# A change to a kernel

A Trainium2 kernel in raw Bass. Each change is traced through the code before it is run; then its result is given, and at the end why.

## The inputs

From the reference program:

~~~python
D_MODEL = 1024
BATCH = 1
SEQ = 512
DEPTH = 1
N_META = 16
HEAD_DIM = 64
N_Q_HEADS = D_MODEL // HEAD_DIM
N_KV_HEADS = N_Q_HEADS // 4
Q_PER_KV = N_Q_HEADS // N_KV_HEADS
WINDOW = 128
BLOCK = 128
ATTN_WIDTH = N_Q_HEADS * HEAD_DIM
KV_WIDTH = N_KV_HEADS * HEAD_DIM
SSM_GROUP = 16
SSM_WIDTH = D_MODEL // 2
SSM_GROUPS = SSM_WIDTH // SSM_GROUP
SSM_STATE = 64
D_FF = ((8 * D_MODEL // 3 + 255) // 256) * 256
NORM_EPS = 1e-6
NEG_INF = -1e30
SPLITS = [ATTN_WIDTH, ATTN_WIDTH + KV_WIDTH, ATTN_WIDTH + 2 * KV_WIDTH,
          ATTN_WIDTH + 2 * KV_WIDTH + SSM_WIDTH,
          ATTN_WIDTH + 2 * KV_WIDTH + SSM_WIDTH + D_MODEL]
IN_WIDTH = SPLITS[-1] + D_MODEL
DEPTH_2 = 2
CHUNK = 64
Q_BLOCK = 128
PLE_DIM = 256
MLA_HEADS = 16
MLA_Q_LORA = D_MODEL // 2
MLA_KV_LORA = D_MODEL // 4
MLA_NOPE = 128
MLA_ROPE = 64
MLA_V = 128
ROPE_THETA = 10000.0
GLA_HEADS = 4
GLA_QK = D_MODEL // 2
GLA_VD = D_MODEL
GLA_DK = GLA_QK // GLA_HEADS
GLA_DV = GLA_VD // GLA_HEADS
def setup_inputs(seed=0):
    out = dict(first_inputs(seed))
    for name, value in second_inputs(seed + 1).items():
        if name != "x":
            out[name + "_2"] = value
    return out
def setup_inputs(seed=0):
    import zlib
    import numpy as np
    out = dict(_drawn_inputs(seed))
    spreads = {}
    factors = {'ffn1_norm': 7.078,
     'mix_norm': 8.0,
     'attn_sinks': 8.0,
     'ssm_a_re': 64.0,
     'ssm_a_im': 3.994,
     'ssm_log_step': 4.087,
     'ssm_b_re': 5.618,
     'ssm_b_im': 5.635,
     'ssm_c_re': 5.594,
     'ssm_c_im': 5.57,
     'ffn2_norm': 8.0,
     'final_norm': 3.138,
     'mla_q_norm_2': 8.0,
     'mla_kv_norm_2': 8.0,
     'mla_w_uq_2': 3.306,
     'mla_w_uk_2': 3.645,
     'gla_b_a_2': 6.144,
     'gla_o_norm_2': 40.145,
     'ln1_g_2': 4.588,
     'ln1_b_2': 4.424,
     'ln2_g_2': 4.331,
     'ln2_b_2': 4.477,
     'ffn_conv_b_2': 8.0,
     'ple_b_gate_2': 64.0}
    for name, (base, spread) in spreads.items():
        noise = np.random.default_rng([zlib.crc32(name.encode()), seed]).standard_normal(out[name].shape)
        drawn = base * np.exp(spread * noise) if base else spread * noise
        out[name] = __import__('jax').numpy.asarray(drawn.astype(out[name].dtype))
    for name, factor in factors.items():
        out[name] = (out[name] * factor).astype(out[name].dtype)
    return out
~~~

## The kernel

This version passes the check below. Parts that the changes do not touch are left out, as marked.

~~~python
from contextlib import ExitStack
import concourse.bass as bass
from concourse import mybir
F32 = mybir.dt.float32
F32R = mybir.dt.float32r
I32 = mybir.dt.int32
ALU = mybir.AluOpType
ACT = mybir.ActivationFunctionType
AX = mybir.AxisListType.X
MUL, ADD, SUB = ALU.mult, ALU.add, ALU.subtract
BASE = 16640
TOP = 229344
# ... lines 13 to 18 left out
H1 = [(0, 264), (264, 264)]
# ... lines 20 to 25 left out
ALPHA = 4 ** 0.25
# ... lines 27 to 43 left out
    def up(self, *keys):
        self.n += self.step
        for k in keys:
            self.at[k] = self.n
        return self.sem, self.step
    def wait_ge(self, e, key):
        if e is COUNTING:
            return
        value = self.n if key is NOW else self.at[key]
        if value > self.seen:
            self.seen = value
            e.wait_ge(self.sem, value)
# ... lines 56 to 78 left out
class Banks:
    def __init__(self, n):
        self.of, self.freed = {}, {}
# ... lines 82 to 85 left out
    def limit(self, n, i=0):
        self.n, self.i = n, i
    def take(self, e, key, b=None):
        if b is None:
            while self.i in self.kept:
                self.i = (self.i + 1) % self.n
            b = self.i
            self.i = (self.i + 1) % self.n
        old = self.holds[b]
        if old is not None and e is not COUNTING:
            self.freed[old].wait_ge(e, ("bank", old))
        self.holds[b] = key
        self.of[key] = b
        return b
    def free(self, tally, key, *keys):
        held = key if isinstance(key, list) else [key]
        for k in held:
            self.freed[k] = tally
        return tally.up(*(("bank", k) for k in held), *keys)
# ... lines 105 to 121 left out
def weight_plan(A):
# ... lines 123 to 128 left out
        for g0, g1 in GROUPS:
# ... lines 130 to 155 left out
    ffn("f1", A["ffn2_w1"][0], "f3", A["ffn2_w3"][0], "f2", A["ffn2_w2"][0], 0)
# ... lines 157 to 171 left out
        up = A["ffn_w_up_2"][i]
# ... lines 173 to 185 left out
    while i < len(plan):
        group = {"f1": 2, "c1": 2, "gs": 3}.get(plan[i][0], 1)
# ... lines 188 to 190 left out
    for n, c in order:
        name, _, kc, _, cuts = plan[n]
# ... lines 193 to 207 left out
def program(nc, A, out):
    with ExitStack() as ctx:
        tallies = []
        def tally(name, step=1):
            tallies.append(Tally(ctx.enter_context(nc.semaphore(name)), step))
            return tallies[-1]
        def landing(name):
            return tally(name, 16)
        s_mm = tally("s_mm")
        s_whi, s_hi, s_fn, s_cp = (tally(n) for n in ("s_whi", "s_hi", "s_fn", "s_cp"))
# ... lines 218 to 224 stand in the diff
        d_mm = [landing(f"d_mm{i}") for i in range(3)]
        d_up, d_ub = ([landing(f"{n}{i}") for i in range(4)] for n in ("d_up", "d_ub"))
        d_yq, d_yl = ([landing(f"{n}{i}") for i in range(4)] for n in ("d_yq", "d_yl"))
        d_snk, d_pr, d_pc, d_inv = (landing(n) for n in ("d_snk", "d_pr", "d_pc", "d_inv"))
        d_prow, d_wa, d_wa2 = landing("d_prow"), landing("d_wa"), landing("d_wa2")
        d_out = [landing(f"d_out{i}") for i in range(3)]
        m = Sbuf(nc, BASE)
        raw = [m(f"raw{i}", [128, RAWCAP]) for i in range(NRAW)]
        uh, ul = m("uh", [128, RING], F32R), m("ul", [128, RING], F32R)
        ident = m("ident", [128, 128])
        ones = m("ones", [128, 128])
        cv = m("cv", [128, 512])
        misc = m("misc", [128, 16])
# ... lines 238 to 243 left out
        psum = ctx.enter_context(nc.psum_tensor("ps", [128, 8, 512], F32))
        bk = Banks(8)
        m1 = Sbuf(nc, PH)
        H = m1("H", [128, 8, T1])
        XH = m1("XH", [128, 8, T1], F32R)
        XL = m1("XL", [128, 8, T1], F32R)
# ... lines 250 to 259 left out
        end_f = m2.at
        m3 = Sbuf(nc, R1)
        xin = m3("xin", [128, 4, 1024])
        mid = R1 + NH * 4 * T1
        m5 = Sbuf(nc, R1 + 8 * 4 * T1)
        crow = m5("crow", [128, 2, 4, 128])
        arow = m5("arow", [32, 2, 2, 64])
        aT = m5("aT", [128, 2, 32])
        assert m5.at <= mid
# ... lines 269 to 274 stand in the diff
        sA1, sA2 = m5("sA1", [128, 32, 16]), m5("sA2", [128, 32, 16])
        assert m5.at <= end_f
        mbg = Sbuf(nc, end_f)
        bgA, bgB = mbg("bgA", [128, 576]), mbg("bgB", [128, 576])
        bgC = mbg("bgC", [128, 528])
        assert mbg.at <= PAR
        st = Sbuf(nc, mbg.at - 2112)("st", [128, 16, 32])
        mst = Sbuf(nc, mbg.at - 2112 - 2304)
        st2, sti = mst("st2", [128, 8, 32]), mst("sti", [128, 32], I32)
# ... lines 284 to 320 left out
        invr, cqv = misc[:, 5:6], misc[:, 8:12]
# ... lines 322 to 371 left out
        scr_y = nc.dram_tensor("scr_y", (4, 128, 8, 66), F32, kind="Internal").ap()
        EPS6, EPS5, SGN, NSGN = (misc[:, i:i + 1] for i in (0, 1, 2, 4))
        one = ones[:, 0:1]
        vbase = {}
        vparts = [[] for _ in range(4)]
        def rows(name, ap, tile, r0, n):
            vbase[name] = 128 * tile + r0
            vparts[tile].append((r0, n, ap))
            return r0 + n
# ... lines 381 to 388 stand in the diff
        r0 = 0
        for name, n in (("mla_q_norm", 4), ("mla_kv_norm", 2), ("gla_b_a", 4), ("gla_o_norm", 8)):
            r0 = rows(name, r8(A[name + "_2"][0]), 1, r0, n)
        r0 = rows("ssm_d", r8(A["ssm_d"][0]), 1, r0, 4)
        r0 = rows("cb", A["ffn_conv_b_2"].rearrange("l (c p) -> (l c) p", p=128), 1, r0, 88)
        cw = A["ffn_conv_w_2"].rearrange("l w (c p) -> l (w c) p", p=128)
# ... lines 395 to 402 stand in the diff
            return col(f"cw{l}", r) if r < 128 else col(f"ct{l}", r - 128)
        hb, xg = cv[:, vbase["ple_b_gate"]:vbase["ple_b_gate"] + 16], cv[:, 112:120]
        plan, units = weight_plan(A)
        final_unit = {x.load: i for i, x in enumerate(units)}
        done = {"sp": 0, "act": 0, "dve": 0, "pe": 0, "act use": 0, "dve use": 0}
        def load_of(name, nth=0):
            runs = [i for i in range(len(plan)) if plan[i][0] == name and (i == 0 or plan[i - 1][0] != name)]
            return runs[nth]
        def loads(e, upto):
            for n in range(done["sp"], min(upto, len(plan))):
                _, src, kc, cols, _ = plan[n]
                i = n % NRAW
                if n >= NRAW:
                    s_wlo.wait_ge(e, ("unit", final_unit[n - NRAW]))
                e.dma_start(raw[i][:, 0:kc * cols].rearrange("p (c n) -> p c n", c=kc), src).then_inc(*d_raw[i].up(n))
                done["sp"] = n + 1
        def halves_of(u):
            x = units[u]
            name, _, kc, cols, _ = plan[x.load]
            v = raw[x.load % NRAW][:, 0:kc * cols].rearrange("p (c n) -> p c n", c=kc)
            src = v[:, x.k0:x.k0 + x.kc, x.c0:x.c0 + x.cols]
            w = x.cols * (2 if x.rep == 2 else 1)
            hi, lo = (t[:, x.at:x.at + x.kc * w].rearrange("p (c n) -> p c n", c=x.kc) for t in (uh, ul))
            if x.rep == 1:
                parts = [(src, hi, lo)]
            elif x.rep == "heads":
                sv = src.rearrange("p c (h n) -> p c h n", h=2)
                parts = [(sv[:, :, :, n0:n1], hi[:, :, d0:d1].rearrange("p c (h n) -> p c h n", h=2),
                          lo[:, :, d0:d1].rearrange("p c (h n) -> p c h n", h=2))
                         for n0, n1, d0, d1 in ((0, 128, 0, 256), (128, 192, 256, 384))]
            else:
                parts = [(src, hi[:, :, r * x.cols:(r + 1) * x.cols], lo[:, :, r * x.cols:(r + 1) * x.cols])
                         for r in range(2)]
            return hi, lo, parts
        def feed_hi(e, name, ahead=1):
            u = done["act use"]
            assert units[u].name == name, (units[u].name, name)
            done["act use"] += 1
            ahead_hi(e, ahead)
        def ahead_hi(e, n):
            for u in range(done["act"], min(done["act use"] + n, len(units))):
                x = units[u]
                d_raw[x.load % NRAW].wait_ge(e, x.load)
                if x.over is not None:
                    s_mm.wait_ge(e, ("unit", x.over))
                for j, (src, h, _) in enumerate(halves_of(u)[2]):
                    e.copy(h, src).then_inc(*s_whi.up((u, j)))
                done["act"] = u + 1
        def feed_lo(e, name, ahead=1):
            u = done["dve use"]
            assert units[u].name == name, (units[u].name, name)
            done["dve use"] += 1
            ahead_lo(e, ahead)
        def ahead_lo(e, n):
            for u in range(done["dve"], min(done["dve use"] + n, len(units))):
                for j, (src, h, l) in enumerate(halves_of(u)[2]):
                    s_whi.wait_ge(e, (u, j))
                    e.tensor_tensor(l, src, h.bitcast(F32), SUB).then_inc(*s_wlo.up(("unit", u)))
                done["dve"] = u + 1
        def next_unit(e, name):
            u = done["pe"]
            assert units[u].name == name, (units[u].name, name)
            done["pe"] += 1
            s_wlo.wait_ge(e, ("unit", u))
            return u
        def mm3(e, o, wh, wl, xh, xl, first, last):
            e.matmul(o, wh, xh, start=first, stop=False)
            e.matmul(o, wh, xl, start=False, stop=False)
            return e.matmul(o, wl, xh, start=False, stop=last)
        def lin(e, name, X, halves, key, xs=None, cols=None, u=None, frees=True):
            if u is None:
                u = next_unit(e, name)
            hi, lo, _ = halves_of(u)
# ... lines 476 to 478 left out
            for hf, (t0, n) in enumerate(halves):
                b = bk.take(e, key + (hf,))
                for k in range(kc):
                    x = k if xs is None else xs[k]
                    s_lo.wait_ge(e, (tag, x))
                    i = mm3(e, psum[0:w1 - w0, b, 0:n], hi[:, k, w0:w1], lo[:, k, w0:w1], xh[:, x, t0:t0 + n],
                            xl[:, x, t0:t0 + n], k == 0, k == kc - 1)
                ends = [("unit", u)] if frees and hf == len(halves) - 1 else []
                i.then_inc(*s_mm.up(key + (hf,), *ends))
            return u
        def lin_piece(e, name, X, t0, n, key, bank, k0, k1):
# ... lines 490 to 494 left out
            hi, lo, _ = halves_of(u)
            for k in range(k0, k1):
                s_lo.wait_ge(e, (tag, k))
                i = mm3(e, psum[:, bk.of[key], 0:n], hi[:, k, :], lo[:, k, :], xh[:, k, t0:t0 + n],
                        xl[:, k, t0:t0 + n], k == 0, k == 7)
            if k1 == 8:
                i.then_inc(*s_mm.up(key, ("unit", u)))
        piece_of = {}
        def lin_pair(e, names, X, halves, keys):
# ... lines 504 to 509 left out
            for k in range(kc):
                s_lo.wait_ge(e, (tag, k))
                for u, key in zip(us, keys):
                    hi, lo, _ = halves_of(u)
                    for hf, (t0, n) in enumerate(halves):
                        i = mm3(e, psum[:, bk.of[key + (hf,)], 0:n], hi[:, k, :], lo[:, k, :], xh[:, k, t0:t0 + n],
                                xl[:, k, t0:t0 + n], k == 0, k == kc - 1)
                        if k == kc - 1:
                            ends = [("unit", u)] if hf == len(halves) - 1 else []
                            i.then_inc(*s_mm.up(key + (hf,), *ends))
        def lin_end(e, name, X, halves, xs, keys, between):
            us, (xh, xl, tag) = [], X
            for hf, (t0, n) in enumerate(halves):
                for j, key in enumerate(keys):
                    if hf == 0:
                        us.append(next_unit(e, name))
                    hi, lo, _ = halves_of(us[j])
                    b = bk.take(e, key + (hf,))
                    kc = units[us[j]].kc
                    for k in range(kc):
# ... lines 530 to 533 left out
                        if k == kc - 1:
                            i.then_inc(*s_mm.up(key + (hf,), *([("unit", us[j])] if hf else [])))
                        if hf:
                            between(j, k)
        def lin_start(e, names, X, halves, keys, between, more=()):
# ... lines 539 to 542 left out
            def chunk(u, key, hf, k):
                t0, n = halves[hf]
                hi, lo, _ = halves_of(u)
                i = mm3(e, psum[:, bk.of[key + (0,)], t0:t0 + n], hi[:, k, :], lo[:, k, :], xh[:, k, t0:t0 + n],
                        xl[:, k, t0:t0 + n], k == 0, k == 7)
                if hf and k == 7:
                    i.then_inc(*s_mm.up(key + (0,), ("unit", u)))
            for name, key in zip(names, keys):
                start(name, key)
            for k in range(9):
                if k < 8:
                    s_lo.wait_ge(e, (tag, k, 0))
# ... lines 555 to 562 left out
            for k in range(4):
                s_lo.wait_ge(e, (tag, k, 1))
                for u, key in us:
                    chunk(u, key, 1, k)
            s_lo.wait_ge(e, (tag, 7, 1))
# ... lines 568 to 570 left out
        def low(e, key):
            (s_pool if key in POOL_LOW else s_lo).wait_ge(e, key)
        POOL_LOW = [("xg", k) for k in range(6)]
        def lin_parts(e, name, X, keys, first, along, behind):
            us, (xh, xl, tag) = [], X
            for part in (range(first), range(first, 8)):
                for j, key in enumerate(keys):
# ... lines 578 to 580 left out
                    hi, lo, _ = halves_of(us[j])
# ... lines 582 to 587 left out
                    if part.start:
                        i.then_inc(*s_mm.up(key + (0,), ("unit", us[j])))
                        behind(j)
        def lin_late(e, name, X, halves, xs, keys, late, between=None):
            us, xh, xl, tag = [], *X
            kc = len(xs)
            for part in (range(0, kc - late), range(kc - late, kc)):
                if part.start and between:
                    between()
                for j, key in enumerate(keys):
# ... lines 598 to 601 left out
                    hi, lo, _ = halves_of(us[j])
                    for hf, (t0, n) in enumerate(halves):
                        for k in part:
                            s_lo.wait_ge(e, (tag, xs[k]))
                            i = mm3(e, psum[:, bk.of[key + (hf,)], 0:n], hi[:, k, :], lo[:, k, :],
                                    xh[:, xs[k], t0:t0 + n], xl[:, xs[k], t0:t0 + n], k == 0, k == kc - 1)
                        if part.start:
                            ends = [("unit", us[j])] if hf == len(halves) - 1 else []
                            i.then_inc(*s_mm.up(key + (hf,), *ends))
        def lin_tok(e, names, X, tiles, ncols, key):
            xh, xl, tag = X
            k0 = 0
            for ui, name in enumerate(names):
                u = next_unit(e, name)
                hi, lo, _ = halves_of(u)
                kc, over = units[u].kc, ui == len(names) - 1
                for ti, t0 in enumerate(tiles):
                    b = bk.take(e, key + (ti,)) if ui == 0 else bk.of[key + (ti,)]
                    for k in range(kc):
                        x = k0 + k
                        s_lo.wait_ge(e, (tag, x))
                        i = mm3(e, psum[:, b, 0:ncols], xh[:, x, t0:t0 + 128], xl[:, x, t0:t0 + 128], hi[:, k, 0:ncols],
                                lo[:, k, 0:ncols], ui == 0 and k == 0, over and k == kc - 1)
                    ends = [("unit", u)] if ti == len(tiles) - 1 else []
                    if over or ends:
                        i.then_inc(*s_mm.up(*([key + (ti,)] if over else []), *ends))
                k0 += kc
        def P(key, n=512, parts=slice(0, 128)):
            return psum[parts, bk.of[key], 0:n]
        def some(halves, hfs):
            return [(hf, span) for hf, span in enumerate(halves) if hfs is None or hf in hfs]
        def colsum(e, tag, parts, halves, hfs=None, bank=None):
            s_cst.wait_ge(e, "ones")
            for hf, (t0, n) in some(halves, hfs):
                b = bk.take(e, (tag, "ss", hf), bank)
                for j, (tile, what, key) in enumerate(parts):
                    what.wait_ge(e, key + (hf,))
                    i = e.matmul(psum[:, b, 0:n], ones[:, :], tile[:, t0:t0 + n], start=j == 0, stop=j == len(parts) - 1)
                i.then_inc(*s_mm.up((tag, "ss", hf)))
        def root(e, tag, halves, scale, eps, r=rbuf, hfs=None):
            s_cst.wait_ge(e, "misc")
            for hf, (t0, n) in some(halves, hfs):
                s_mm.wait_ge(e, (tag, "ss", hf))
                e.activation(r[:, t0:t0 + n], P((tag, "ss", hf), n), ACT.Sqrt, bias=eps,
                             scale=scale).then_inc(*bk.free(s_fn, (tag, "ss", hf), (tag, "rt", hf)))
        def inverse(e, tag, halves, r=rbuf, hfs=None):
# ... lines 648 to 654 left out
        def add_square(e, tag, k, span, hfs=(0,)):
            t0, n = span
            s_cst.wait_ge(e, "misc")
# ... lines 658 to 662 left out
        def scaled(tag, X, C, T, src, gname, t0=0):
            def dve_piece(e, k):
                tp = tmps[(t0 + k) % NTMP][:, 0:T]
                if k >= NTMP:
                    s_lo.wait_ge(e, (tag, k - NTMP))
                e.scalar_tensor_tensor(tp, src[:, k, 0:T], col(gname, k), rbuf[:, 0:T], MUL, MUL).then_inc(
# ... lines 669 to 671 left out
                e.tensor_tensor(X[1][:, k, 0:T], tp, X[0][:, k, 0:T].bitcast(F32), SUB).then_inc(*s_lo.up((tag, k)))
            def act(e):
                for k in range(C):
                    s_dv.wait_ge(e, (tag, "y", k))
                    e.copy(X[0][:, k, 0:T], tmps[(t0 + k) % NTMP][:, 0:T]).then_inc(*s_hi.up((tag, k)))
# ... lines 677 to 681 left out
        def gained_act(e, tag, X, k, src, gname):
            e.activation(X[0][:, k, 0:src.shape[-1]], src, ACT.Identity, scale=col(gname, k)).then_inc(
                *s_hi.up((tag, k)))
        def gained_dve(e, tag, X, k, src, gname):
            n = src.shape[-1]
            s_hi.wait_ge(e, (tag, k))
            e.scalar_tensor_tensor(X[1][:, k, 0:n], src, col(gname, k), X[0][:, k, 0:n].bitcast(F32), MUL, SUB).then_inc(
                *s_lo.up((tag, k)))
# ... lines 690 to 692 left out
        def rms_pe(e, tag, halves):
            colsum(e, tag, [(accs[0], s_pool, (tag, "acc", 6)), (tmps[6], s_fn, (tag, "sq", 7))], halves)
        def rms_act(e, tag, halves, r):
            root(e, tag, halves, 1.0 / 1024, EPS6, r)
        def scale_dve(e, key, dst, r, *done):
            s_mm.wait_ge(e, key)
            e.tensor_tensor(dst, P(key, dst.shape[-1]), r, MUL).then_inc(*bk.free(s_dv, key, *done))
        X1, MIX = (XH, XL, "ffn1"), (XH, XL, "mix")
        def setup_sp(e):
            x = A["x"][0]
# ... lines 703 to 711 stand in the diff
                    e.dma_start(vrows[r:r + n, tile, :], ap).then_inc(*d_vr[tile].up("rows"))
            loads(e, 3)
            for j in range(2):
                e.dma_start(arow[:, 0, j, :], A["ssm_a_re"][0]).then_inc(*d_ar.up("a"))
                e.dma_start(arow[:, 1, j, :], A["ssm_a_im"][0]).then_inc(*d_ar.up("a"))
            ls = A["ssm_log_step"]
            e.dma_start(st[:, 0, :], bass.AP(tensor=ls.tensor, offset=ls.offset, ap=[[0, 128], [1, 32]])).then_inc(
                *d_ls.up("step"))
            br, bi = (A[n][0].rearrange("g n c -> n g c") for n in ("ssm_b_re", "ssm_b_im"))
            e.dma_start(sB1[0:64, :, :], br).then_inc(*d_sb.up("b"))
# ... lines 722 to 730 left out
        def setup_pool(e):
            e.memset(ident[:, :], 0.0).then_inc(*s_cst.up("zero"))
            s_cst.wait_ge(e, "zero")
            e.affine_select(out=ident[:, :], in_=ident[:, :], compare_op=ALU.not_equal, fill=1.0, base=0,
                            pattern=[[-1, 128]], channel_multiplier=1).then_inc(*s_cst.up("ident"))
            e.memset(ones[:, :], 1.0).then_inc(*s_cst.up("ones"))
            for j, (p0, p1, c, v) in enumerate(((0, 128, 0, 1e-6), (0, 128, 1, 1e-5), (0, 64, 2, 1.0), (64, 128, 2, -1.0),
                                                (0, 64, 4, -1.0), (64, 128, 4, 1.0))):
                if j:
                    s_cst.wait_ge(e, NOW)
                e.memset(misc[p0:p1, c:c + 1], v).then_inc(*s_cst.up("misc"))
            rms_pool(e, "ffn1", (0, T1))
        def columns_pe(e, tile):
            b = bk.take(e, ("cv", tile))
            d_vr[tile].wait_ge(e, "rows")
            e.transpose(psum[:, b, 0:nv[tile]], vrows[0:nv[tile], tile, :],
                        ident[0:nv[tile], 0:nv[tile]]).then_inc(*s_mm.up(("cv", tile)))
        def columns_dve(e, tile):
# ... lines 749 to 801 stand in the diff
                    if norm and c == 0:
                        norm()
                    if c > 1 or norm:
                        lin(e, n3, X, halves, (st, "b", c))
                    param.step()
                    side.step()
                    param.step()
                    side.step()
                xs = [c % NH for c in range(g0, g1)]
                hid = (HH, HL, (st, "hid", grp))
                lin_late(e, n2, hid, halves, xs, [(st, "d", grp, mm) for mm in range(late)], 4)
                side.step()
                side.step()
                for mm in range(late, ends if grp else 8):
                    lin(e, n2, hid, halves, (st, "d", grp, mm), xs=xs)
                    if grp and mm == 3 and shift:
                        shift()
                    side.step()
            side.drain()
        def ffn_act(e, st, names, halves, gate, down, side, param, ends, before=None, norm=None, fed=0, late=2, shift=False):
            n1, n3, n2 = names
            pipe = Steps()
            for grp, (g0, g1) in enumerate(GROUPS):
                for c in range(g0, g1):
                    if before:
                        before(c)
                    if c > 2 or norm and c >= fed:
                        feed_hi(e, n1)
                    param.step()
                    side.step()
                    if c > 1 or norm:
                        feed_hi(e, n3)
                    param.step()
                    pipe.step()
                    side.step()
                    if norm and c == 0:
                        norm()
                    pipe.add(gate(e, st, grp, c))
                    param.step()
                    side.step()
                feed_hi(e, n2, late - 1)
                pipe.drain()
                for _ in range(1, late):
                    feed_hi(e, n2)
                for mm in range(ends if grp else 8):
                    if mm >= late:
                        feed_hi(e, n2)
                    if grp and mm == 2 and shift:
                        ahead_hi(e, 3)
                    down(e, st, grp, mm)
                    side.step()
        def ffn_dve(e, st, names, halves, gate, down, side, param, ends, before=None, norm=None, fed=0, late=2, shift=False):
            n1, n3, n2 = names
            pipe = Steps()
            for grp, (g0, g1) in enumerate(GROUPS):
                for c in range(g0, g1):
                    if before:
                        before(c)
                    if c > 2 or norm and c >= fed:
                        feed_lo(e, n1)
                    param.step()
                    side.step()
                    if c > 1 or norm:
                        feed_lo(e, n3)
                    param.step()
                    pipe.step()
                    side.step()
                    if norm and c == 0:
                        norm()
                    pipe.add(gate(e, st, grp, c))
                    param.step()
# ... lines 873 to 889 left out
        def silu_act(T, war):
            def gate(e, st, grp, c):
                a, t = (x[:, 0:T] for x in silu_tiles(c))
                s_dv.wait_ge(e, (st, "scaled", c))
                if c > 2:
                    s_lo.wait_ge(e, ((st, "hid", int(c - 3 >= NH)), (c - 3) % NH))
                e.activation(t, a, ACT.Tanh, scale=0.5).then_inc(*s_fn.up((st, "tanh", c)))
# ... lines 897 to 903 left out
        def silu_dve(T, halves, norm, war):
            def gate(e, st, grp, c):
# ... lines 906 to 908 left out
                for hf, (t0, n) in enumerate(halves):
                    s_dv.wait_ge(e, (norm, "r", hf))
# ... lines 911 to 967 left out
        def precise_exp(e, o, a, k, r, p):
# ... lines 969 to 973 left out
            cs = [1.0, 0.5, 1 / 6, 1 / 24, 1 / 120, 1 / 720, 1 / 5040]
# ... lines 975 to 994 left out
        def param_pe(e):
            b = bk.take(e, "aT")
            d_ar.wait_ge(e, "a")
            for j in range(2):
                t = e.transpose(psum[:, b, 32 * j:32 * j + 32], arow[:, j, :, :].rearrange("p a n -> p (a n)"),
                                ident[0:32, 0:32])
            t.then_inc(*s_mm.up("aT"))
            yield
            d_cr.wait_ge(e, "c")
            for s in range(2):
                b = bk.take(e, ("sA", s))
                for q in range(4):
                    t = e.transpose(psum[:, b, 128 * q:128 * q + 128], crow[:, s, q, :], ident[:, :])
                t.then_inc(*s_mm.up(("sA", s)))
# ... lines 1009 to 1014 left out
        def param_dve(e):
# ... lines 1016 to 1080 left out
            s_cst.wait_ge(e, "misc")
# ... lines 1082 to 1161 left out
        def s5_pe(e):
            yield
            for hq in range(8):
                yield
                yield
                b = bk.take(e, ("s5t", hq))
                s_pool.wait_ge(e, ("s5", hq, 0))
                for g in range(4):
                    t = e.transpose(psum[:, b, 128 * g:128 * g + 128], bgA[:, 128 * g:128 * g + 128], ident[:, :])
                t.then_inc(*s_mm.up(("s5t", hq)))
                yield
                yield
                b = bk.take(e, ("s5k", hq))
                s_pool.wait_ge(e, ("s5", hq, 1))
                for g in range(4):
                    t = e.matmul(psum[0:16, b, 128 * g:128 * g + 128], sP1[:, 4 * hq + g, :],
                                 bgA[:, 144 * g:144 * g + 128], start=True, stop=True)
                t.then_inc(*s_mm.up(("s5k", hq)))
                yield
                yield
# ... lines 1182 to 1200 left out
        def starts(param, side, make_param, make_side):
            def before(c):
                if c == 7:
                    param.drain()
                    side.add(make_side())
                elif 0 < c < 7:
                    if c == 1:
                        param.add(make_param())
                    param.step()
            return before
        F1 = ("f1", "f3", "f2")
        def first_pe(e):
# ... lines 1213 to 1221 stand in the diff
                    starts(param, side, lambda: param_act(e), lambda: s5_act(e)), lambda: rms_act(e, "ffn1", H1, rbuf), 1)
            side.drain()
# ... lines 1224 to 1232 stand in the diff
        def first_pool(e):
            for _ in s5_pool(e):
                pass
            rms_pool(e, "mix", (0, T1))
        def hidden_over(e):
            s_mm.wait_ge(e, ("F1", "d", 1, 7, 1))
        def ssm_sp(e):
            first_u = load_of("u")
            loads(e, first_u + 3)
# ... lines 1242 to 1245 left out
            for hq in range(8):
# ... lines 1247 to 1251 left out
                if hq == 4:
                    loads(e, first_u + 4)
                if hq == 6:
                    loads(e, first_u + 5)
        kio, kkv = tmps[3][:, 0:66], tmps[3][:, 66:330].rearrange("p (g k) -> p g k", g=4)
        rmix, vmix = mbuf[:, 16:528], misc[:, 5:10]
        def ssm_pool(e):
            hidden_over(e)
            s_mm.wait_ge(e, ("mix", "ss", 1))
# ... lines 1261 to 1314 left out
        def u_dve(e, q):
            for hf, (t0, n) in enumerate(H1):
                s_dv.wait_ge(e, ("mix", "r", hf))
# ... lines 1318 to 1392 left out
        def ssm_act(e):
# ... lines 1394 to 1404 left out
            for hq in range(8):
                if hq in (0, 2):
                    feed_hi(e, "k")
                if hq == 4:
# ... lines 1409 to 1411 left out
                    for i in (1, 3):
                        s_mm.wait_ge(e, ("v", i))
                        e.activation(V[:, i, :], P(("v", i), 256), ACT.Identity, scale=vmix[:, i:i + 1]).then_inc(
# ... lines 1415 to 1474 left out
        def y_dve(e, q):
# ... lines 1476 to 1480 left out
            e.scalar_tensor_tensor(uv, uv, col("ssm_d", q), yv3, MUL, ADD).then_inc(*s_dv.up(("Yd", q)))
# ... lines 1482 to 1491 left out
        def y_act(e, q):
# ... lines 1493 to 1500 left out
            e.activation(a, a, ACT.Tanh, scale=0.7978845608028654).then_inc(*s_fn.up(("Yth", q)))
# ... lines 1502 to 1522 left out
        def scores_pe(e, i):
            g, n = i // 4, i % 4
            keys = spans(n)
# ... lines 1526 to 1614 left out
        def values_pe(e, i):
            g, n = i // 4, i % 4
            keys = spans(n)
# ... lines 1618 to 1647 left out
        def ga_act(e, name, c):
            if name == "ga":
                s_dv.wait_ge(e, ("ga in", c))
                e.activation(Mg[:, c, :], Mg[:, c, :], ACT.Tanh, scale=0.5).then_inc(*s_fn.up(("ga", c)))
# ... lines 1652 to 1755 left out
        def merge_act(e):
# ... lines 1757 to 1760 left out
            for c in range(8):
                g1, g2 = tmps[2 * c % 6][:, 0:512], tmps[(2 * c + 1) % 6][:, 0:512]
# ... lines 1763 to 1766 left out
                e.activation(g1, g1, ACT.Tanh, scale=0.5).then_inc(*s_fn.up())
                s_mm.wait_ge(e, ("sb", c, 0))
                e.activation(g2, P(("sb", c, 0)), ACT.Tanh, scale=0.5).then_inc(
                    *bk.free(s_fn, ("sb", c, 0), ("gates", c)))
                s_dv.wait_ge(e, ("merged", c))
                e.copy(MH[:, c, :], g1).then_inc(*s_hi.up(("M", c)))
# ... lines 1773 to 1777 left out
        def merge_dve(e):
            for q in range(4):
                s_hi.wait_ge(e, ("Y", q))
                e.tensor_tensor(YL[:, q, :], U[:, q, 16:528], YH[:, q, :].bitcast(F32), SUB).then_inc(*s_lo.up(("Y", q)))
            for c in range(8):
                g1, g2 = tmps[2 * c % 6][:, 0:512], tmps[(2 * c + 1) % 6][:, 0:512]
                for name in ("gs", "sa", "sb"):
                    if c or name != "gs":
                        feed_lo(e, name)
                    if c and name == "gs":
                        if c > 2:
                            s_lo.wait_ge(e, ("M", c - 3))
# ... lines 1790 to 1794 left out
                e.scalar_tensor_tensor(g1, g1, 1.0, g2, ADD, MUL).then_inc(*s_dv.up())
                s_dv.wait_ge(e, NOW)
                e.scalar_tensor_tensor(g1, Mg[:, c, :], 2.0, g1, MUL, ADD).then_inc(*s_dv.up(("merged", c)))
                s_hi.wait_ge(e, ("M", c))
                e.tensor_tensor(ML[:, c, :], g1, MH[:, c, :].bitcast(F32), SUB).then_inc(*s_lo.up(("M", c)))
# ... lines 1800 to 1813 left out
        def positions_sp(e):
# ... lines 1815 to 1820 left out
            s_cst.wait_ge(e, "misc")
            e.dma_start(invr, A["inv_freq"]).then_inc(*d_inv.up("f"))
        def positions_pe(e):
# ... lines 1824 to 1827 left out
            e.transpose(psum[:, b, 0:4], prf4, ident[0:4, 0:4]).then_inc(*s_mm.up("cq"))
# ... lines 1829 to 1874 left out
        def second_pe(e):
            param, side = Steps(), Steps()
            side.add(positions_pe(e))
            ffn_pe(e, "F2", F1, X2, H2, side, param, 8, norm=lambda: rms_pe(e, "ffn2", H2))
        def second_act(e):
            param, side = Steps(), Steps()
            side.add(positions_act(e))
            ffn_act(e, "F2", F1, H2, silu_act(T2, second_war), down_act(16, T2, "x0", X0, "final"), side, param, 8,
                    norm=lambda: rms_act(e, "ffn2", H2, rbuf))
            side.drain()
        def second_dve(e):
            param, side = Steps(), Steps()
            side.add(positions_dve(e))
            ffn_dve(e, "F2", F1, H2, silu_dve(T2, H2, "ffn2", second_war), down_dve(H2, 16, T2, "x0", X0, "final"), side,
                    param, 8, norm=lambda: inverse(e, "ffn2", H2, rbuf))
# ... lines 1890 to 1897 left out
        def kr_over(e):
            s_lo.wait_ge(e, ("xk", 1))
            s_dv.wait_ge(e, ("xk", "y", 1))
            s_dv.wait_ge(e, ("rope", "kr", 0))
        def cq_over(e):
            s_mm.wait_ge(e, ("cq", 3, 0))
            s_lo.wait_ge(e, ("xq", 3))
# ... lines 1905 to 1963 left out
        def query_norm_act(e):
            s_mm.wait_ge(e, "qss")
            e.activation(rq, P("qss", 4), ACT.Sqrt, bias=EPS5, scale=1.0 / 512).then_inc(*bk.free(s_fn, "qss", "qrt"))
        def latent_first_dve(e):
# ... lines 1968 to 1991 left out
            e.tensor_tensor(KRL[:, :], KR, KRH[:, :].bitcast(F32), SUB).then_inc(*s_lo.up("KR"))
# ... lines 1993 to 1997 left out
        def latent_first_pool(e):
            s_dv.wait_ge(e, ("x0", "r", 0))
            for k in range(8):
                s_lo.wait_ge(e, ("x0", k))
# ... lines 2002 to 2030 left out
        def queries_dve(e, p):
# ... lines 2032 to 2034 left out
            else:
                cq_over(e)
                s_lo.wait_ge(e, "KR")
# ... lines 2038 to 2062 left out
        def latent_scores_pe(e, h):
            p, hh = h // 2, h % 2
            s_lo.wait_ge(e, "KR")
            s_lo.wait_ge(e, ("qr", p))
# ... lines 2067 to 2170 left out
        def latent_project_dve(e, half):
            for c in range(5 if half else 8):
                if half == 0 or c:
                    feed_lo(e, "mo", 2 if half and c == 2 else 1)
                s_mm.wait_ge(e, ("mproj", half, c, 0))
# ... lines 2176 to 2179 left out
                e.scalar_tensor_tensor(HV[:, c, :], HV[:, c, :], 1.0 if half else xg[:, c:c + 1], P(("mproj", half, c, 0)),
                                       MUL, ADD).then_inc(*bk.free(s_dv, ("mproj", half, c, 0), ("mh", half, c),
# ... lines 2182 to 2270 left out
        def layer_pool(e, tag, xt):
# ... lines 2272 to 2282 left out
            s_mm.wait_ge(e, (xt, "shift"))
# ... lines 2284 to 2291 left out
            def late(k, hf):
# ... lines 2293 to 2308 left out
        def layer_shift_pe(e, xt):
            b = bk.take(e, (xt, "shift"))
            s_pool.wait_ge(e, (xt, "two"))
            e.matmul(psum[:, b, :], ones[:, :], accs[1][:, 0:512], start=True, stop=True).then_inc(
# ... lines 2313 to 2321 left out
        def layer_shift_dve(e, tag, xt, before):
            s_mm.wait_ge(e, (xt, "shift"))
            p = P((xt, "shift"))
            for k in (3, 0, 1, 2, 4, 5, 6, 7):
# ... lines 2326 to 2331 left out
                d.then_inc(*(bk.free(s_dv, (xt, "shift"), (xt, "c", k)) if k == 7 else s_dv.up((xt, "c", k))))
# ... lines 2333 to 2365 left out
        def layer_root_act(e, xt, hf):
            s_dv.wait_ge(e, (xt, "var", hf))
            s_cst.wait_ge(e, "misc")
            e.activation(part(rbuf, hf), part(VAR, hf), ACT.Sqrt, bias=EPS5).then_inc(*s_fn.up((xt, "rt", hf)))
        def layer_ready_act(e):
            s_cst.wait_ge(e, "misc")
            e.activation(misc[:, 3:4], one, ACT.Sqrt, bias=EPS5).then_inc(*s_fn.up())
        def layer_high_act(e, xt, i, which, hf, ks):
            for k in ks:
                s_dv.wait_ge(e, (xt, "g", k, hf))
                e.activation(part(XH2[:, k, :], hf), in_h(k, hf), ACT.Identity,
                             bias=col(f"ln{which}_b", 8 * i + k)).then_inc(*s_hi.up((xt, k, hf)))
        def layer_bias_act(e, xt, i, which):
            for k in range(8):
                s_lo.wait_ge(e, (xt, k))
                e.activation(HV[:, k, :], HV[:, k, :], ACT.Identity, bias=col(f"ln{which}_b", 8 * i + k)).then_inc(
# ... lines 2382 to 2428 left out
        def conv_gate_act(l):
            def gate(e, st, grp, c):
                yu, yg, a = conv_tiles(c)
                if c > 4:
                    s_lo.wait_ge(e, ((st, "hid", int(c - 5 >= NH)), (c - 5) % NH))
                if c > 2:
                    s_dv.wait_ge(e, (st, "in", c - 3))
                for y, ab, cc in ((yu, "a", c), (yg, "b", c + 22)):
                    s_mm.wait_ge(e, (st, ab, c, 0))
                    e.activation(y, P((st, ab, c, 0)), ACT.Identity, bias=col("cb", 44 * l + cc),
                                 scale=tap(l, 2, cc)).then_inc(*s_fn.up((st, "tap", ab, c)))
# ... lines 2440 to 2446 left out
                e.activation(a, a, ACT.Tanh, scale=0.7978845608028654).then_inc(*s_fn.up((st, "gth", c)))
# ... lines 2448 to 2481 left out
        def conv_down_dve(l):
            def down(e, st, grp, mm):
# ... lines 2484 to 2491 left out
                else:
                    s_cp.wait_ge(e, (f"x1{l}", "b", mm))
                    e.scalar_tensor_tensor(h, h, 2.0 * ALPHA, p, MUL, ADD).then_inc(*bk.free(s_dv, (st, "d", grp, mm, 0)))
# ... lines 2495 to 2541 left out
        def tail_pe(e, l):
# ... lines 2543 to 2546 left out
            ffn_pe(e, st, CONV, (XH2, XL2, f"x1{l}"), H2, side, none, 5, shift=lambda: layer_shift_pe(e, x2),
                   late=3)
# ... lines 2549 to 2581 left out
        def tail_act(e, l):
# ... lines 2583 to 2619 left out
            s_dv.wait_ge(e, "hb")
            for c in range(8):
# ... lines 2622 to 2627 left out
                e.activation(gate_tile(c), P(("pg", l, c, 0)), ACT.Tanh, scale=0.5,
                             bias=hb[:, 8 * l + c:8 * l + c + 1]).then_inc(*bk.free(s_fn, ("pg", l, c, 0), ("pg", l, c)))
# ... lines 2630 to 2685 left out
        def gla_sp(e):
            s_lo.wait_ge(e, ("x20", 7))
# ... lines 2688 to 2698 left out
        def gate_dve(e, c):
            z, y = GL[:, c, :], KT[:, c, :]
            s_mm.wait_ge(e, ("gz", c))
            e.tensor_scalar(z, P(("gz", c)), col("gla_b_a", c), None, ADD).then_inc(*bk.free(s_dv, ("gz", c)))
# ... lines 2703 to 2737 left out
        def gate_unit_act(e, c):
# ... lines 2739 to 2742 left out
            e.activation(a, P(("gr", c, 0)), ACT.Tanh, scale=0.5).then_inc(*s_fn.up(("gr", c)))
# ... lines 2744 to 2763 left out
                e.tensor_copy(cur[:, :], p).then_inc(*bk.free(s_dv, ("up", h, n), ("st", h, n)))
# ... lines 2765 to 2808 left out
        def head_high_act(e, h):
            s_mm.wait_ge(e, ("gr", 7, 0))
            for v, o in enumerate(head_tiles(h)):
                s_dv.wait_ge(e, ("hg", h, v))
                e.copy(XH2[:, 2 * h + v, :], o).then_inc(*s_hi.up(("xg", 2 * h + v)))
# ... lines 2814 to 2820 left out
        def head_gate_dve(e, h):
            s_dv.wait_ge(e, (("hs", h), "r", 0))
            for v, o in enumerate(head_tiles(h)):
                c = 2 * h + v
                e.scalar_tensor_tensor(o, o, col("gla_o_norm", c), root_tile(h)[:, 0:512], MUL, MUL).then_inc(*s_dv.up())
# ... lines 2826 to 2828 left out
        def head_low(e, h, what):
            for v, o in enumerate(head_tiles(h)):
                c = 2 * h + v
                s_hi.wait_ge(e, ("xg", c))
                e.tensor_tensor(XL2[:, c, :], o, XH2[:, c, :].bitcast(F32), SUB).then_inc(*what.up(("xg", c)))
# ... lines 2834 to 2885 left out
        def gla_act(e):
# ... lines 2887 to 2889 left out
            for c in range(4):
                feed_hi(e, "gq", 3 if c == 3 else 1)
                s_mm.wait_ge(e, ("gq", c, 0))
                e.activation(GQ[:, c, :], P(("gq", c, 0)), ACT.Copy, scale=128 ** -0.5).then_inc(
# ... lines 2894 to 2897 left out
            for c in range(4):
                s_fn.wait_ge(e, ("ge", c))
                e.activation(KT[:, c, :], KT[:, c, :], ACT.Ln, bias=one).then_inc(*s_fn.up(("gl", c)))
# ... lines 2901 to 3025 left out
        def gla_pool(e):
# ... lines 3027 to 3031 left out
            for k in range(8):
                s_lo.wait_ge(e, ("x3", k))
                s_pool.wait_ge(e, NOW)
                e.tensor_scalar(HV[:, k, :], HV[:, k, :], ALPHA, None, MUL).then_inc(*s_pool.up(("alpha", k)))
# ... lines 3036 to 3108 left out
        with nc.Block() as engines:
            @engines.tensor
            def _(e):
# ... lines 3112 to 3114 left out
            def _(e):
# ... lines 3116 to 3118 left out
            def _(e):
# ... lines 3120 to 3122 left out
            def _(e):
# ... lines 3124 to 3126 left out
            def _(e):
# ... lines 3128 to 3154 left out
~~~

## The check

Each version is built for the chip and then run in the instruction-level simulator with its race detector on. The run must end, and the outputs must be finite and agree with the reference within bounds. A version can fail by a data race, a semaphore race, a deadlock, NaN or inf, wrong values, a read of memory that it has not written, or a refusal by the build. The simulator fills memory that was never written with NaN and refuses most reads of bytes that still belong to an earlier tile.

## Change 1, to the kernel above

~~~diff
--- before.py
+++ after.py
@@ -218,7 +218,7 @@
         s_wlo, s_lo, s_par, s_dv = (tally(n) for n in ("s_wlo", "s_lo", "s_par", "s_dv"))
         s_cst, s_pool = tally("s_cst"), tally("s_pool")
         d_raw = [landing(f"d_raw{i}") for i in range(NRAW)]
-        d_x, d_xme = [landing(f"d_x{i}") for i in range(4)], landing("d_xme")
+        d_x, d_xme, d_g1 = [landing(f"d_x{i}") for i in range(2)], landing("d_xme"), landing("d_g1")
         d_vr = [landing(f"d_vr{i}") for i in range(4)]
         d_ar, d_ls, d_sb, d_cr = (landing(n) for n in ("d_ar", "d_ls", "d_sb", "d_cr"))
         d_kz, d_m0, d_m1, d_m2, d_k, d_b = (landing(n) for n in ("d_kz", "d_m0", "d_m1", "d_m2", "d_k", "d_b"))
@@ -269,6 +269,7 @@
         m3.at = mid
         xme = m3("xme", [16, 1024])
         vrows = m3("vrows", [128, 4, 128])
+        g1row, g1 = m3("g1row", [8, 128]), m3("g1", [128, 8])
         m5.at = mid + 7 * 4 * T1
         assert m3.at <= m5.at
         sB1, sB2 = m5("sB1", [128, 32, 16]), m5("sB2", [128, 32, 16])
@@ -381,8 +382,7 @@
         def r8(ap):
             return ap.rearrange("(c p) -> c p", p=128)
         r0 = 0
-        for name, ap in (("ffn1", A["ffn1_norm"][0]), ("mix", A["mix_norm"][0]), ("ffn2", A["ffn2_norm"][0]),
-                         ("final", A["final_norm"])):
+        for name, ap in (("mix", A["mix_norm"][0]), ("ffn2", A["ffn2_norm"][0]), ("final", A["final_norm"])):
             r0 = rows(name, r8(ap), 0, r0, 8)
         for name in ("ln1_g", "ln1_b", "ln2_g", "ln2_b", "ple_b_gate"):
             r0 = rows(name, A[name + "_2"].rearrange("l (c p) -> (l c) p", p=128), 0, r0, 16)
@@ -395,8 +395,10 @@
         for l in range(2):
             rows(f"cw{l}", cw[l, 0:128, :], 2 + l, 0, 128)
             rows(f"ct{l}", cw[l, 128:132, :], 1, r0 + 4 * l, 4)
-        nv = [112, r0 + 8, 128, 128]
+        nv = [104, r0 + 8, 128, 128]
         def col(name, i=0):
+            if name == "ffn1":
+                return g1[:, i:i + 1]
             return cv[:, vbase[name] + i:vbase[name] + i + 1]
         def tap(l, w, c):
             r = w * 44 + c
@@ -703,9 +705,10 @@
             for half in range(2):
                 cs = slice(512 * half, 512 * half + 512)
                 for i in range(4):
-                    e.dma_start(xin[:, i, cs], x[i * 128:(i + 1) * 128, cs]).then_inc(*d_x[i].up(half))
+                    e.dma_start(xin[:, i, cs], x[i * 128:(i + 1) * 128, cs]).then_inc(*d_x[half].up("x"))
                 if half == 0:
                     e.dma_start(xme[:, :], A["meta_tokens"]).then_inc(*d_xme.up("x"))
+                    loads(e, 1)
             loads(e, 2)
             for tile in range(1, 4):
                 for r, n, ap in vparts[tile]:
@@ -749,53 +752,76 @@
             s_mm.wait_ge(e, ("cv", tile))
             e.tensor_copy(cv[:, 128 * tile:128 * tile + nv[tile]], P(("cv", tile), nv[tile])).then_inc(
                 *bk.free(s_dv, ("cv", tile), ("col", tile)))
+        def turn_input_pe(e, c):
+            b = bk.take(e, ("xt", c))
+            d_x[c // 4].wait_ge(e, "x")
+            for i in range(4):
+                t = e.transpose(psum[:, b, i * 128:(i + 1) * 128], xin[:, i, c * 128:(c + 1) * 128], ident[:, :])
+            t.then_inc(*s_mm.up(("xt", c)))
         def setup_pe(e):
             s_cst.wait_ge(e, "ident")
-            columns_pe(e, 0)
+            b = bk.take(e, "g1")
+            d_g1.wait_ge(e, "row")
+            e.transpose(psum[:, b, 0:8], g1row[:, :], ident[0:8, 0:8]).then_inc(*s_mm.up("g1"))
+            for c in range(2):
+                turn_input_pe(e, c)
             b = bk.take(e, "xm")
             d_xme.wait_ge(e, "x")
             for c in range(8):
                 t = e.transpose(psum[:, b, 16 * c:16 * c + 16], xme[:, c * 128:(c + 1) * 128], ident[0:16, 0:16])
             t.then_inc(*s_mm.up("xm"))
-            for c in range(8):
-                b = bk.take(e, ("xt", c))
-                for i in range(4):
-                    d_x[i].wait_ge(e, c // 4)
-                    t = e.transpose(psum[:, b, i * 128:(i + 1) * 128], xin[:, i, c * 128:(c + 1) * 128], ident[:, :])
-                t.then_inc(*s_mm.up(("xt", c)))
+            for c in range(2, 4):
+                turn_input_pe(e, c)
+            u = next_unit(e, "f1")
+            keys = [("F1", "a", 0, hf) for hf in range(2)]
+            for key in keys:
+                bk.take(e, key)
+            hi, lo, _ = halves_of(u)
+            for k in range(8):
+                if k < 4:
+                    turn_input_pe(e, 4 + k)
+                s_lo.wait_ge(e, ("ffn1", k))
+                for (t0, n), key in zip(H1, keys):
+                    i = mm3(e, psum[:, bk.of[key], 0:n], hi[:, k, :], lo[:, k, :], XH[:, k, t0:t0 + n],
+                            XL[:, k, t0:t0 + n], k == 0, k == 7)
+                    if k == 7:
+                        i.then_inc(*s_mm.up(key, *([("unit", u)] if key == keys[1] else [])))
         def setup_act(e):
+            e.dma_start(g1row[:, :], r8(A["ffn1_norm"][0])).then_inc(*d_g1.up("row"))
             for r, n, ap in vparts[0]:
                 e.dma_start(vrows[r:r + n, 0, :], ap).then_inc(*d_vr[0].up("rows"))
-            s_dv.wait_ge(e, ("col", 0))
+            s_cst.wait_ge(e, "ones")
+            e.activation(misc[:, 3:4], one, ACT.Identity, scale=one).then_inc(*s_fn.up())
+            s_dv.wait_ge(e, "g1")
             for c in range(8):
                 if c == 4:
-                    feed_hi(e, "f1")
+                    feed_hi(e, "f1", 0)
                 s_dv.wait_ge(e, ("h0", c))
                 gained_act(e, "ffn1", X1, c, H[:, c, :], "ffn1")
                 square(e, "ffn1", c, H[:, c, :], (0, T1), (0, 1))
+            ahead_hi(e, 1)
         def setup_dve(e):
-            columns_dve(e, 0)
+            s_mm.wait_ge(e, "g1")
+            e.tensor_copy(g1[:, :], P("g1", 8)).then_inc(*bk.free(s_dv, "g1", "g1"))
             s_mm.wait_ge(e, "xm")
             e.tensor_copy(H[:, :, 0:16], P("xm", 128).rearrange("p (c n) -> p c n", n=16)).then_inc(
                 *bk.free(s_dv, "xm", "hm"))
-            s_dv.wait_ge(e, ("col", 0))
-            e.tensor_scalar(hb, hb, 0.5, None, MUL).then_inc(*s_dv.up("hb"))
-            e.tensor_scalar(xg, cv[:, vbase["final"]:vbase["final"] + 8], ALPHA, None, MUL).then_inc(*s_dv.up("xg"))
             for c in range(9):
+                if c == 4:
+                    feed_lo(e, "f1", 0)
                 if c < 8:
                     s_mm.wait_ge(e, ("xt", c))
                     e.tensor_copy(H[:, c, 16:528], P(("xt", c))).then_inc(*bk.free(s_dv, ("xt", c), ("h0", c)))
-                if c == 5:
-                    feed_lo(e, "f1")
                 if c:
                     gained_dve(e, "ffn1", X1, c - 1, H[:, c - 1, :], "ffn1")
-        def ffn_pe(e, st, names, X, halves, side, param, ends, before=None, norm=None, shift=None, late=2):
+            ahead_lo(e, 1)
+        def ffn_pe(e, st, names, X, halves, side, param, ends, before=None, norm=None, fed=0, shift=None, late=2):
             n1, n3, n2 = names
             for grp, (g0, g1) in enumerate(GROUPS):
                 for c in range(g0, g1):
                     if before:
                         before(c)
-                    if c > 2 or norm:
+                    if c > 2 or norm and c >= fed:
                         lin(e, n1, X, halves, (st, "a", c))
                     param.step()
                     side.step()
@@ -1213,9 +1239,9 @@
             param, side = Steps(), Steps()
             def norm():
                 rms_pe(e, "ffn1", H1)
-                for tile in range(1, 4):
+                for tile in range(4):
                     columns_pe(e, tile)
-            ffn_pe(e, "F1", F1, X1, H1, side, param, 8, starts(param, side, lambda: param_pe(e), lambda: s5_pe(e)), norm)
+            ffn_pe(e, "F1", F1, X1, H1, side, param, 8, starts(param, side, lambda: param_pe(e), lambda: s5_pe(e)), norm, 1)
         def first_act(e):
             param, side = Steps(), Steps()
             ffn_act(e, "F1", F1, H1, silu_act(T1, s5_war), down_act(0, T1, "mix", MIX, "mix"), side, param, 8,
@@ -1224,9 +1250,12 @@
         def first_dve(e):
             param, side = Steps(), Steps()
             def norm():
-                for tile in range(1, 4):
+                for tile in range(4):
                     columns_dve(e, tile)
                 inverse(e, "ffn1", H1, rbuf)
+                s_dv.wait_ge(e, ("col", 0))
+                e.tensor_scalar(hb, hb, 0.5, None, MUL).then_inc(*s_dv.up("hb"))
+                e.tensor_scalar(xg, cv[:, vbase["final"]:vbase["final"] + 8], ALPHA, None, MUL).then_inc(*s_dv.up("xg"))
             ffn_dve(e, "F1", F1, H1, silu_dve(T1, H1, "ffn1", s5_war), down_dve(H1, 0, T1, "mix", MIX, "mix"), side, param, 8,
                     starts(param, side, lambda: param_dve(e), lambda: s5_dve(e)), norm, 1)
             side.drain()
~~~

### Trace

1. The hunks in order.
   - Semaphores: `d_x` shrinks from four to two, and `d_g1` is new.
   - SBUF: `g1row` [8,128] and `g1` [128,8] are placed after `vrows`.
   - Column table: `ffn1` leaves tile 0, so `nv[0]` goes from 112 to 104, and `col("ffn1", i)` reads `g1`.
   - SP: each half of `xin` counts on one semaphore, and `loads(e, 1)` comes between the halves.
   - PE setup: transposes `g1row`, splits up the input transposes, and runs the first `f1` product (`("F1","a",0,hf)`) interleaved with `xt` 4 to 7.
   - ACT setup: loads `g1row`, writes `misc[:, 3:4]`, and waits on "g1" instead of ("col",0).
   - DVE setup: copies `g1`. The column copy and the `hb`/`xg` scaling leave.
   - `ffn_pe` gains `fed`. `first_pe` passes 1, and the norm callbacks of PE and DVE now run tiles 0 to 3.

2. Semaphore counts. Four DMAs call `d_x[half].up("x")`, each adding 16, so "x" stands at 64. `d_x[c // 4].wait_ge(e, "x")` therefore asks for the full total of its half. Partial counts from DMAs sharing a semaphore cannot meet it, since the total needs every increment. `d_g1` has a single DMA and a wait for 16. Both close.

3. Space. From `mid`, `xme` takes 4096 bytes per partition, `vrows` 2048, `g1row` 512 and `g1` 32, which makes 6688. The bound is `m5.at = mid + 7 * 4 * T1`; T1 = 528 from H1, so 14784 bytes. It fits.

4. Columns. Three names of 8 rows plus five of 16 give 104, which matches `nv[0]`. `xg` at 112:120 stays clear of the copied columns 0:104. `vbase["ple_b_gate"]` is 88, so `hb` is 88:104, inside the copy. The indices close.

5. Who writes `g1` before it is read? PE transposes `g1row` after `d_g1`, into `psum[:, b, 0:8]`, with a legal 8x8 identity. DVE waits `s_mm` "g1" and copies, and `bk.free(s_dv, "g1", "g1")` ups the key. ACT waits `s_dv` "g1" before `gained_act`. DVE's `gained_dve` waits `s_hi`, which follows that ACT read. The names `g1` in `ffn_*` are local to those functions and do not reach `col`. Closed.

6. `e.activation(misc[:, 3:4], one, ...)`: `ones` is awaited through `s_cst` "ones". Pool's memsets touch columns 0, 1, 2 and 4 only, so column 3 is not shared with them. ACT with SBUF operands is legal. Closed.

7. The removed ACT wait on ("col",0). Later ACT work waits `s_dv` at `(st, "scaled", c)`, produced in the DVE gate that is added after `norm()`. The count on `s_dv` is cumulative and DVE is strict FIFO, so that value covers the column copy too. `hb` and `xg` follow `s_dv.wait_ge(e, ("col", 0))` on DVE. Closed.

8. Can setup itself stall? PE issues xt 0 to 3, then waits for unit 0 in `next_unit`. ACT's `feed_hi(e, "f1", 0)` uses up unit 0: "act use" becomes 1 and the bound is 1, so unit 0 is made at c = 4, needing of the h0 copies only 0 to 3 before it. DVE's `feed_lo` at c = 4 precedes its wait for xt 4. So unit 0 arrives without xt 4. Then at k = 0 PE issues xt 4 and waits ("ffn1", 0), made at DVE trip c = 1. At k = 3 it has issued xt 7, and ("ffn1", 3) needs DVE trip 4, which needs xt 4. At k = 7 the low half comes at DVE trip 8, which needs no new transpose. No cycle here.

9. Unit bookkeeping. `next_unit(e, "f1")` in setup consumes unit 0, and `norm and c >= fed` with fed = 1 skips the product at c = 0. The next PE unit is `f3`. ACT and DVE already passed 1. The `("F1","a",0,hf)` keys match the `(st, "a", c)` plus hf used by `lin`. Closed.

10. Banks: does the round robin come back to a held bank? `Banks(8)`, and `take` advances `self.i` by one. Counting from 0: "g1" 0, xt 0 and xt 1 in 1 and 2, "xm" 3, xt 2 and xt 3 in 4 and 5, ("F1","a",0,0) 6, ("F1","a",0,1) 7. Then xt 4 takes 0 (waits the `g1` copy), xt 5 takes 1, xt 6 takes 2, xt 7 takes 3. All of these holders are freed by DVE in setup.

11. Next comes `ffn_pe` at c = 0. `before(0)` does nothing, since `starts` acts only for 0 < c <= 7. `param` and `side` are empty. `lin` for `n1` is skipped. `norm()` runs `rms_pe`, whose `colsum` takes two banks: ss 0 in 4 and ss 1 in 5, both free after the xt 2 and xt 3 copies. Then `columns_pe(e, 0)` calls `bk.take(e, ("cv", tile))`: bank 6, whose holder is ("F1","a",0,0). So PE runs `self.freed[old].wait_ge(e, ("bank", old))` before transposing tile 0.

12. Who frees ("F1","a",0,0)? The `a` product must be scaled by the root. The gate of `silu_dve` opens with `s_dv.wait_ge(e, (norm, "r", hf))`; its evacuation lines are left out, but `scale_dve` frees through `s_dv` and ACT's gate waits `(st, "scaled", c)` on `s_dv`. In `ffn_dve` the order is `norm()` and only afterwards `pipe.add(gate(e, st, grp, c))`. DVE's `norm` starts with `columns_dve(e, tile)` for tile 0, which does `s_mm.wait_ge(e, ("cv", tile))`, and `inverse`, which makes "r", stands after all four tiles.

13. The cycle: PE waits for DVE to scale ("a",0,0) before it transposes tile 0. DVE waits for the tile 0 transpose before it reaches `inverse` and the gate. Neither can move. Does it rest on the starting index or on `kept`, whose initial lines are left out? From ("a",0,0) there are exactly eight takes to cv 0: a1, xt 4 to 7, ss 0, ss 1, cv 0. With eight banks that is the same bank for any start, and fewer usable banks only bring the return sooner.

14. Did the earlier order avoid it? There: cv 0 in 0, xm 1, xt 0 to 7 in 2 to 7, 0 and 1; a in 2 and 3; ss in 4 and 5; cv 1 to 3 in 6, 7 and 0. Then `b` takes 1 and 2, and bank 2 waits for a scale that DVE reaches without `b`. So the passing code had no cycle; the four xt banks after `a` plus tile 0 in the norm create this one.

15. The faults weighed: the counts, space, new operands and ordering close. The bank wait of step 13 is certain on every schedule and comes at c = 0 of the first FFN, before any output. The forecast is a deadlock between PE and DVE.

Verdict before the run: it deadlocks (chance of passing: 4 in 100).

### Result

The version deadlocked.

~~~text
DeadlockException: Deadlock detected!
simulate(): machine quiescent with 30 timeline(s) still parked — deadlock:
  core 0 I-15738: parked on SemWait { wait: SyncWait { sync_type: semaphore, id: 108, ant_name: Some("s_dv"), wait_mode: sem_ge_imm, wait_value: Some(20), wait_reg: None }, receive_overhead_ns: 8 }
  core 0 I-18750: parked on SemWait { wait: SyncWait { sync_type: semaphore, id: 100, ant_name: Some("s_mm"), wait_mode: sem_ge_imm, wait_value: Some(15), wait_reg: None }, receive_overhead_ns: 7 }
[cut]
~~~

## Trying a fix

Step 13's cycle. DVE's `s_mm` 15 is ("cv", 0); counting ups, PE stands at 14. PE's `s_dv` 20 is the scale of ("F1","a",0,0), while DVE stands at 10. The message is cut afterwards. Tile 0 needs banks free without that scale: those of `xt` 4 to 7.

~~~diff
--- before.py
+++ after.py
@@ -745,5 +745,5 @@
             rms_pool(e, "ffn1", (0, T1))
         def columns_pe(e, tile):
-            b = bk.take(e, ("cv", tile))
+            b = bk.take(e, ("cv", tile), bk.of[("xt", 4 + tile)])
             d_vr[tile].wait_ge(e, "rows")
             e.transpose(psum[:, b, 0:nv[tile]], vrows[0:nv[tile], tile, :],
@@ -1242,4 +1242,5 @@
                 for tile in range(4):
                     columns_pe(e, tile)
+                bk.limit(8, bk.of[("cv", 1)])
             ffn_pe(e, "F1", F1, X1, H1, side, param, 8, starts(param, side, lambda: param_pe(e), lambda: s5_pe(e)), norm, 1)
         def first_act(e):
~~~

Each column tile now waits only for a setup copy that DVE makes before its norm, so all four transposes run and `inverse` is reached. `limit` restarts the round robin at the bank of ("cv", 1), where the passing kernel put the first `f3` product, so later bank numbers match that kernel; the two `a` banks come round later than there. The left-out lines of `Banks` and the gate, or a hidden second fault, remain the risk. Chance of passing: 83 in 100.

The patched version passed the check.

The pass confirms that taking the column tiles off the `a` banks cures the fault (not run on a chip). Moving tile 0 alone would not: a take with a given bank leaves the cursor where it is, so tile 1 would then take the bank of ("F1","a",0,0). The first edit breaks the cycle; it was not run without `bk.limit`, which changes only later takes. Lost is the cursor's free choice of bank for the tiles. "`s_dv` 20 is the scale" guessed at left-out lines: it may be ACT's wait for `(st, "scaled", 0)`. "waits only for a setup copy" is false: `columns_pe` also waits on `d_vr`.

## Why change 1 failed

The deciding waits are in the code: an engine does not pass a wait that is not met, and `take` waits for whoever frees the bank's old holder. A take that still has to wait must not stand in front of work that the freeing engine needs before it can free that holder. Before the change, tile 0 was taken in setup and the norm's three tiles took banks last held by `xt` 4 to 6, which DVE freed in setup. The semaphore waits are real, so a chip would hang too (not run).

The trace in hindsight. The forecast was right, by the real cause. Steps 10 to 13 decided it, and their takes and bank numbers agree on a recount. Step 12 took the freeing of the product through `s_dv` from `scale_dve`, since the gate's evacuation lines are left out; the pass of the patched version is better support than the parked `s_dv` wait, whose engine the message does not name. The bank numbers of step 10 assume a start at 0 and an empty `kept`; by step 13 the cycle needs neither. No second fault was named and none showed; the pass supports the closings of steps 2 to 9 in the simulator.

To carry over. When a product is started earlier while its reader stays behind a callback on the reader's own engine, count the round-robin bank takes after the product's first one, up to the last take that this callback waits for. If the count reaches the number of usable banks, check that the holder can be freed without the take that comes back to its bank.
